# A change to a kernel

A Trainium2 kernel in Tile. Each change is traced through the code before it is run; then its result is given, and at the end why.

## The inputs

From the reference program:

~~~python
D_MODEL = 1024
BATCH = 1
SEQ = 512
DEPTH = 1
GRID_W = 64
CTX_LEN = 256
D_MIX = D_MODEL
GLA_WIDTH = D_MIX // 2
POOL_WIDTH = D_MIX - GLA_WIDTH
GLA_HEADS = 4
GLA_DV = GLA_WIDTH // GLA_HEADS
GLA_DK = GLA_DV // 2
GLA_QK = GLA_HEADS * GLA_DK
GATE_RANK = 16
GATE_NORMALIZER = 16.0
GLA_CHUNK = 64
POOL_GROUPS = 4
POOL_GC = POOL_WIDTH // POOL_GROUPS
POOL_WINDOWS = (2, 4, 8, 16)
N_EXPERTS = 32
TOP_K = 4
D_FF = D_MODEL
SWIGLU_LIMIT = 7.0
SWIGLU_ALPHA = 1.702
EXPERT_BLOCK = 128
N_MOD = 6
EPS = 1e-6
D_IN = 2 * GLA_QK + 2 * GLA_WIDTH + 2 * GATE_RANK + POOL_WIDTH
SPLIT_POINTS = (GLA_QK, 2 * GLA_QK, 2 * GLA_QK + GLA_WIDTH, 2 * GLA_QK + 2 * GLA_WIDTH,
                2 * GLA_QK + 2 * GLA_WIDTH + GATE_RANK, 2 * GLA_QK + 2 * GLA_WIDTH + 2 * GATE_RANK)
CHUNK = 64
D_MIX_2 = D_MODEL
N_GROUPS = 4
GW = D_MIX_2 // N_GROUPS
HEAD_DIM = 64
N_HEADS_GROUP = GW // HEAD_DIM
ATTN_LEFT_CHUNKS = 8
N_BAND = ATTN_LEFT_CHUNKS + 1
REL_CLIP = 256
NEG_INF = -1e30
def setup_inputs(seed=0):
    out = dict(first_inputs(seed))
    for name, value in second_inputs(seed + 1).items():
        if name != "x":
            out[name + "_2"] = value
    return out
def setup_inputs(seed=0):
    import zlib
    import numpy as np
    out = dict(_drawn_inputs(seed))
    spreads = {}
    factors = {'norm_mix_w': 3.553,
     'gla_norm_w': 6.421,
     'b_router': 20.713,
     'b_gu': 33.716,
     'b_down': 39.03,
     'attn_rel_bias_2': 2.909,
     'rwkv_w2_2': 4.448,
     'rwkv_a0_2': 2.799,
     'rwkv_ln_b_2': 5.35,
     'lru_ba_2': 64.0,
     'lru_bx_2': 41.637,
     'norm_mlp_w': 8.0}
    for name, (base, spread) in spreads.items():
        noise = np.random.default_rng([zlib.crc32(name.encode()), seed]).standard_normal(out[name].shape)
        drawn = base * np.exp(spread * noise) if base else spread * noise
        out[name] = __import__('jax').numpy.asarray(drawn.astype(out[name].dtype))
    for name, factor in factors.items():
        out[name] = (out[name] * factor).astype(out[name].dtype)
    return out
~~~

## The kernel

This version passes the check below. Parts that the changes do not touch are left out, as marked.

~~~python
from collections import deque
from contextlib import ExitStack
import numpy as np
import concourse.bass as bass
import concourse.tile as tile
from concourse import mybir
from concourse._compat import with_exitstack
F32 = mybir.dt.float32
F32R = mybir.dt.float32r
F16 = mybir.dt.float16
BF16 = mybir.dt.bfloat16
I32 = mybir.dt.int32
# ... lines 13 to 16 left out
PSUM = bass.MemoryType.PSUM
DRAM = bass.MemoryType.DRAM
P = 128
T = 512
D = 1024
KD = D // P
NT = T // P
TC = 256
NTC = TC // P
TA = T + TC
NE = 32
FF = 1024
# ... lines 29 to 34 stand in the diff
WIN2_ORDER = (2560, 2048, 1792, 2304, 768, 1536, 1024, 1280, 0, 256, 512, 2688, 2944)
SMALLS = [
    ("cvec", 16), ("b_ada", 48), ("norm_mix_w", 8), ("b_gk", 4), ("gla_norm_w", 1), ("pool_scale", 4),
    ("lb_logits", 2), ("hgrn_norm", 2), ("mu", 7), ("w0", 2), ("a0", 2),
    ("k_k", 2), ("k_a", 2), ("r_k", 2), ("ln_w", 2), ("ln_b", 2), ("conv_w", 8), ("conv_b", 2), ("ba", 2),
# ... lines 40 to 56 left out
CONSTS2 = [(f"lv{l}", 64) for l in LEVELS] + [("m_lt", 64), ("m_le", 64), ("blk", 128)]
# ... lines 58 to 63 left out
def shape_consts2():
# ... lines 65 to 71 left out
    c["blk"] = np.arange(128)[:, None] // 64 == np.arange(128)[None, :] // 64
# ... lines 73 to 81 left out
    same = (s // 64) == (t // 64)
# ... lines 83 to 94 left out
def pool_consts():
    rows, cols = T // 64, 64
    out = np.zeros((4, T, T), np.float32)
    def one(n, w):
        pos = np.arange(n)
        lo = w // 2
# ... lines 101 to 107 left out
        mc, cc = one(cols, w)
# ... lines 109 to 111 left out
def smalls_layout(i):
    def cm(v):
# ... lines 114 to 138 left out
class Ring:
    def __init__(self, nc):
        self.nc = nc
        self.free, self.live, self.limit = deque(), deque(), {}
        self.plan, self.tiles, self.issued = [], {}, 0
    def extend(self, pool, n, prefix=None):
        self.limit[id(pool)] = prefix
        for _ in range(n):
# ... lines 147 to 149 left out
    def fill(self):
        while self.issued < len(self.plan) and self.free:
            pool = self.free.popleft()
            key, shape, src = self.plan[self.issued]
# ... lines 154 to 156 left out
            t = pool.tile(shape, F32, tag="ring", name=f"w_{self.issued}")
# ... lines 158 to 161 left out
    def get(self, key):
        self.fill()
        return self.tiles[key]
    def done(self, n=1):
        for _ in range(n):
# ... lines 167 to 170 left out
def tile_blocks(ctx, tc, A, out, taps=None, stop=None):
    nc = tc.nc
    V, S, G, PE = nc.vector, nc.scalar, nc.gpsimd, nc.tensor
    uid = [0]
    def tl(pool, shape, dt=F32, tag=None, bufs=None):
        uid[0] += 1
        kw = {}
        if bufs is not None:
            kw["bufs"] = bufs
        return pool.tile(shape, dt, tag=tag, name=f"{tag}_{uid[0]}", **kw)
# ... lines 181 to 183 left out
    def mm(o, l, r, start, stop):
        PE.matmul(o, l, r, start=start, stop=stop, skip_group_check=True)
    def rsqrt(pool, y, x, scale, eps, n):
        m = tl(pool, [P, n], F32, "rsq_m", 2)
        V.tensor_scalar(m, x, scale, eps, op0=ALU.mult, op1=ALU.add)
        h = tl(pool, [P, n], I32, "rsq_h", 2)
        V.tensor_scalar(h, m.bitcast(I32), 1, None, op0=ALU.arith_shift_right)
# ... lines 191 to 199 left out
    ringp = ctx.enter_context(tc.tile_pool(name="ringp", bufs=NRING, side="right"))
# ... lines 201 to 212 left out
    def SM(n, j=None):
        a, b = SOFF[n]
        return sm[:, a:b] if j is None else sm[:, a + j:a + j + 1]
    ring = Ring(nc)
    ring.extend(ringp, NRING)
    crp = ctx.enter_context(ExitStack())
    prp = crp.enter_context(tc.tile_pool(name="prp", bufs=NFIRST, side="right", reuse_waits="tile"))
# ... lines 220 to 267 left out
    def split(pool, src, tag, bufs, shape=None):
        shape = list(shape or src.shape)
        hi = tl(pool, shape, F32R, tag + "h", bufs)
        lo = tl(pool, shape, F32R, tag + "l", bufs)
        S.copy(hi, src)
        V.tensor_tensor(lo, src, hi.bitcast(F32), op=ALU.subtract)
        return hi, lo
# ... lines 275 to 277 left out
    with ExitStack() as c1:
        ps = c1.enter_context(tc.tile_pool(name="ps1", bufs=8, space=PSUM))
        def bank(shape=None, bufs=None):
            return tl(ps, shape or [P, 512], F32, "bank")
        def ada_rest(pool, rows, half):
# ... lines 283 to 296 left out
            for q in range(4):
                pq = bank()
                mm(pq, ones, acc[:, q * 512:(q + 1) * 512], True, True)
                hs = slice((q % 2) * 512, (q % 2) * 512 + 512)
# ... lines 301 to 306 left out
        with ExitStack() as c2:
            with ExitStack() as c3:
                px = c3.enter_context(tc.tile_pool(name="px", bufs=1, side="right", reuse_waits="tile"))
# ... lines 310 to 320 left out
                for i in range(6):
                    junk = tl(pn, [P, D], BF16, "junk", 2)
                    src = xt[:, i, :] if i < NT else ct[:, i - NT, :]
# ... lines 324 to 341 left out
                for i in range(6):
                    src = xt[:, i, :] if i < NT else ct[:, i - NT, :]
# ... lines 344 to 358 left out
                pg = c2.enter_context(tc.tile_pool(name="pg", bufs=1, reuse_waits="tile"))
# ... lines 360 to 370 left out
                def wblk(a, w):
                    hi = tl(px, [P, KD, 256], F32R, "wbh", 2)
                    lo = tl(px, [P, KD, 256], F32R, "wbl", 2)
                    src = ring.get(("win", a))
# ... lines 375 to 399 left out
                hi, lo = wblk(256, 256)
                for b in range(2):
                    cm_gemm(hi, lo, b * P, XC, lambda acc, t0, n, b=b: S.copy(qk[f"k{b}"][:, t0:t0 + n], acc[:, :n]))
                for half in range(2):
                    hi, lo = wblk(512 + 256 * half, 256)
                    tm_gemm(hi, lo, [4, 5, 0, 1, 2, 3],
                            lambda acc, i, half=half: S.copy(vt[:, i, half * 256:half * 256 + 256], acc[:, :256]))
                hi, lo = wblk(0, 256)
# ... lines 408 to 410 left out
                hi, lo = wblk(1536, 128)
                cm_gemm(hi, lo, 0, XC, lambda acc, t0, n: S.copy(r_sb[:, t0:t0 + n], acc[0:32, :n]))
                for half in range(2):
                    hi, lo = wblk(1568 + 256 * half, 256)
                    tm_gemm(hi, lo, range(NT),
                            lambda acc, i, half=half: S.copy(plt[:, i, half * 256:half * 256 + 256], acc[:, :256]))
                for half in range(2):
                    hi, lo = wblk(1024 + 256 * half, 256)
# ... lines 419 to 429 left out
            pmix = c1.enter_context(tc.tile_pool(name="pmix", bufs=1, side="right", reuse_waits="tile"))
            mix = tl(pmix, [P, KD, T], F32, "mix")
            with tc.tile_pool(name="ppool", bufs=1, reuse_waits="tile") as pq_:
# ... lines 433 to 445 left out
            pl = c2.enter_context(tc.tile_pool(name="pl", bufs=1, reuse_waits="tile"))
# ... lines 447 to 451 left out
            for j in range(4):
                e = tl(pl, [P, TA], F32, f"cum{j}", 1)
                m = tl(pl, [P, TA], F32, "gm", 4)
                for (t0, n) in ((0, T), (T, TC)):
                    pz = bank()
# ... lines 457 to 472 left out
            at = [tl(pl, [P, NT, P], F32, f"at{dr}", 1) for dr in range(2)]
# ... lines 474 to 476 left out
            for pr in range(2):
                for j in (pr, 2 + pr):
# ... lines 479 to 487 left out
                    qi = tl(pl, [P, T], F32, "qi", 3)
                    dm = tl(pl, [P, T], F32, "gt2", 2)
                    kl = tl(pl, [P, TA], F32, "gm", 4)
# ... lines 491 to 502 left out
                    klt = tl(pl, [P, 6, P], F32, "klt", 2)
# ... lines 504 to 536 left out
                for hh in range(2):
                    h = 2 * pr + hh
                    rw = slice(hh * 64, hh * 64 + 64)
# ... lines 540 to 547 left out
                    po = bank()
                    first = True
                    for i in range(NT):
# ... lines 551 to 553 left out
                        first = False
# ... lines 555 to 560 left out
                    sq = tl(pl, [P, T], F32, "gt2", 2)
# ... lines 562 to 569 left out
        prow = c1.enter_context(tc.tile_pool(name="prow", bufs=1, side="right", reuse_waits="tile"))
# ... lines 571 to 574 left out
        with tc.tile_pool(name="pada", bufs=1, reuse_waits="tile") as pada:
# ... lines 576 to 580 left out
        prt = cr.enter_context(tc.tile_pool(name="prt", bufs=1, reuse_waits="tile"))
# ... lines 582 to 596 left out
        with tc.tile_pool(name="pwo", bufs=1, reuse_waits="tile") as pw:
# ... lines 598 to 629 left out
            for i in range(NT):
# ... lines 631 to 659 left out
                nm = tl(pw, [P, 1], F32, "nm", 2)
# ... lines 661 to 694 left out
            cmx = tl(pw, [P, 4], F32, "cmx")
# ... lines 696 to 703 left out
    with ExitStack() as c1:
        prg = c1.enter_context(tc.tile_pool(name="prg", bufs=NMOE, side="right", reuse_waits="tile"))
        ring.extend(prg, NMOE, ("gu", "dn"))
        pe = c1.enter_context(tc.tile_pool(name="pe", bufs=1, reuse_waits="tile"))
        ps = c1.enter_context(tc.tile_pool(name="ps2", bufs=1, space=PSUM, reuse_waits="tile"))
# ... lines 709 to 712 left out
        for n in range(3):
            braw = tl(pe, [P, FF], F32, "yout", 2)[0:NE]
            src = A["b_gu"][:, n * FF:(n + 1) * FF] if n < 2 else A["b_down"]
# ... lines 716 to 724 left out
        def tr_bank(shape=None):
# ... lines 726 to 817 left out
    with tc.If(nr > 0):
        with tc.tile_pool(name="pov", bufs=1) as pv, tc.tile_pool(name="psv", bufs=1, space=PSUM) as pz:
            pmc = tl(pv, [P, NE, NT], F16, "pmc")
            V.tensor_copy(pmc, pm16)
            with tc.For_i(0, nr, 1):
                V.tensor_scalar(pmc, pmc, -float(P), None, op0=ALU.add)
                with tc.For_i(0, NE, 1) as ev:
# ... lines 825 to 878 left out
                    pdn = tl(pz, [P, D], F32, "pdn")
# ... lines 880 to 891 left out
    if True:
        if stop == "moe":
            for nm, t_ in (("y", y_dram),):
                if taps and nm in taps:
                    nc.sync.dma_start(taps[nm], t_)
            return
    x2_dram = tl(dram, [T, D], F32, "x2_dram")
    cgo = ctx.enter_context(ExitStack())
# ... lines 900 to 905 stand in the diff
    hl_ = tl(phT, [P, KD, T], F32R, "h2l")
    def transposed(pool, bank, src, dst_h, dst_l, i):
        ts = slice(i * P, (i + 1) * P)
        for hf in range(2):
            pt = bank()
            for k in range(4):
                PE.transpose(pt[:, k * P:(k + 1) * P], src[:, (hf * 4 + k) * P:(hf * 4 + k + 1) * P], ident)
            p3 = pt.rearrange("p (k c) -> p k c", c=P)
            ks = slice(hf * 4, hf * 4 + 4)
            S.copy(dst_h[:, ks, ts], p3)
            V.tensor_tensor(dst_l[:, ks, ts], p3, dst_h[:, ks, ts].bitcast(F32), op=ALU.subtract)
    with tc.tile_pool(name="pf", bufs=1, reuse_waits="tile") as pf, \
            tc.tile_pool(name="psf", bufs=1, space=PSUM, reuse_waits="tile") as psf:
# ... lines 919 to 922 left out
        for i in range(NT):
# ... lines 924 to 946 left out
            transposed(pf, lambda: tl(psf, [P, 512], F32, "tr", 4), t, hh_, hl_, i)
    tap("h2h", hh_.bitcast(F32))
    tap("h2l", hl_.bitcast(F32))
# ... lines 950 to 952 left out
    ck = ctx.enter_context(ExitStack())
    pk = ck.enter_context(tc.tile_pool(name="pk", bufs=1, reuse_waits="tile"))
# ... lines 955 to 959 left out
    def C2(n):
        return cs2[:, COFF2[n][0]:COFF2[n][1]]
# ... lines 962 to 965 left out
    def hs(hh):
        return slice(hh * 64, hh * 64 + 64)
# ... lines 968 to 980 stand in the diff
    pwb = cwb.enter_context(tc.tile_pool(name="pwb", bufs=1, side="right", reuse_waits="tile"))
    prx = ctx.enter_context(ExitStack())
    pr = prx.enter_context(tc.tile_pool(name="prw", bufs=1, reuse_waits="tile"))
    def gemms():
        blocks = []
        for a in WIN2_ORDER:
            w = 128 if a == 2560 else 256
            for b in range(w // P):
# ... lines 989 to 1008 stand in the diff
            yield
    def received(cb, acc):
        if 14 <= cb < 21:
            j = cb - 14
# ... lines 1013 to 1019 stand in the diff
            gin[cb] = x
        elif cb in (21, 22):
            x = tl(pgo, [P, T + 3], F32, f"in{cb}")
            G.memset(x[:, 0:3], 0.0)
            S.copy(x[:, 3:T + 3], acc)
            gin[cb] = x
        else:
# ... lines 1027 to 1029 left out
            else:
                S.copy(t, acc)
            gin[cb] = t
    KAPPA = float(np.exp(-0.5))
# ... lines 1034 to 1042 stand in the diff
        bs = slice(b * P, (b + 1) * P)
        if b == 0:
            lora = tl(pw, [P, 256], F32, "lora")
            nc.scalar.dma_start(lora, A["lora"])
            gin["lora"] = lora
            S.activation(lo[0:32], lo[0:32], AF.Tanh)
            S.activation(lo[64:128], lo[64:128], AF.Sigmoid)
        lora = gin["lora"]
        sg, av = wide("sg"), wide("av")
        pz = bk()
        mm(pz, lora[0:32, bs], lo[0:32, :], True, True)
        S.activation(sg, pz, AF.Sigmoid, bias=SM("w0", b))
# ... lines 1055 to 1064 stand in the diff
        cs3 = c64(cs)
        V.tensor_tensor(phi[:, 0:7], cs3[:, 0:7, 63], cs3[:, 0:7, 31], op=ALU.subtract)
        V.tensor_tensor(phi[:, 0:7], phi[:, 0:7], cs3[:, 1:8, 31], op=ALU.add)
        S.activation(phi[:, 0:7], phi[:, 0:7], AF.Exp, scale=-KAPPA)
        ep = wide("ep")
        V.tensor_tensor(c64(ep), cs3, cs3[:, :, 31:32].broadcast_to([P, 8, 64]), op=ALU.subtract)
        V.tensor_tensor(sg, ep, sg, op=ALU.subtract)
        S.activation(sg, sg, AF.Exp, scale=-KAPPA)
        S.activation(cs, ep, AF.Exp, scale=KAPPA)
        S.activation(ep, ep, AF.Exp, scale=-KAPPA)
        while 16 + b not in gin:
            yield
        k_ = gin[16 + b]
        kk, sq = wide("kk"), wide("sq")
        S.mul(kk, k_, SM("k_k", b))
        S.activation(sq, kk, AF.Square)
        pz = bk([P, NT, 2])
        for i in range(NT):
            mm(pz[:, i], sq[:, i * P:(i + 1) * P], C2("blk")[:, 0:P:64], True, True)
        n8, r8 = tl(pw, [P, 8], F32, "n8", 2), tl(pw, [P, 8], F32, "r8", 2)
        V.tensor_scalar(n8, pz.rearrange("p n h -> p (n h)"), 1e-24, None, op0=ALU.max)
        rsqrt(pw, r8, n8, 1.0, 0.0, 8)
        yield
        V.tensor_scalar(sq, av, -1.0, SM("k_a", b), op0=ALU.add, op1=ALU.mult)
        k2 = k_
        V.scalar_tensor_tensor(k2, sq, 1.0, k_, op0=ALU.add, op1=ALU.mult)
        kt = wide("kt")
        V.tensor_tensor(kt, k2, cs, op=ALU.mult)
# ... lines 1093 to 1100 stand in the diff
                mm(pz[hs(hh), i * P:(i + 1) * P], r8[:, 2 * i + hh:2 * i + hh + 1].broadcast_to([P, 64]), ident, True, True)
        V.tensor_tensor(kk, kk, pz, op=ALU.mult)
        ar = tl(pw, [P, NT, 2, P], F32, "ar", 1)
        V.scalar_tensor_tensor(ar[:, :, 0, :], t128(kk), -1.0, t128(sg), op0=ALU.mult, op1=ALU.mult)
        V.tensor_tensor(ar[:, :, 1, :], t128(r_), t128(ep), op=ALU.mult)
        V.tensor_tensor(kk, kk, av, op=ALU.mult)
        bt = wide("bt")
        V.tensor_tensor(bt, kk, cs, op=ALU.mult)
        yield
        lb = tl(pw, [P, 2, NT, 3, 64], F32, "lb", 1)
        lk = tl(pw, [P, 2, NT, 2, 64], F32, "lk", 1)
        m2 = cs2[:, COFF2["m_lt"][0]:COFF2["m_le"][1]].rearrange("p (z c) -> p z c", z=2)
        for src, dst in ((bt, lb), (kt, lk)):
            pl4 = [bk([P, NT, 2, 64]) for _ in range(2)]
            for i in range(NT):
                for cc in range(2):
                    for hh in range(2):
                        mm(pl4[hh][hs(cc), i], src[hs(hh), i * P + cc * 64:i * P + cc * 64 + 64],
                           ar[hs(hh), i, :, hs(cc)], True, True)
# ... lines 1120 to 1123 left out
        ktm, vtm = (tl(pw, [P, NT, P], F32, n, 1) for n in ("ktm", "vtm"))
        while 18 + b not in gin:
            yield
        v_ = gin[18 + b]
        for n, src in enumerate((None, bt, kt, v_)):
            pt = bk()
            for i in range(NT):
                PE.transpose(pt[:, i * P:(i + 1) * P], ar[:, i, 0, :] if n == 0 else src[:, i * P:(i + 1) * P], ident)
            if n == 2:
                S.copy(ktm, t128(pt))
            elif n == 3:
                S.copy(vtm, t128(pt))
            else:
                pv = pt.rearrange("p (n h c) -> p h n c", h=2, c=64)
                for hh in range(2):
# ... lines 1139 to 1153 stand in the diff
                for cc in range(2):
                    mm(o[hs(cc), n], l[hs(cc), n], r[hs(cc), n], True, True)
        def nxt(l):
            nl = sq8("tA")
            V.tensor_tensor(nl, nab, lvl(l), op=ALU.mult)
            return nl
        xt_ = sq8("kt")
        V.tensor_tensor(xt_, nab, lvl(1), op=ALU.mult)
        V.tensor_tensor(xt_, xt_, C("id64").unsqueeze(1).broadcast_to([P, 8, 64]), op=ALU.add)
        nl = nxt(2)
        pt = bk([P, 8, 64])
        for n in range(8):
            for cc in range(2):
                mm(pt[hs(cc), n], xt_[hs(cc), n], C("id64")[hs(cc)], True, True)
        x_ = sq8("bt")
        S.copy(x_, pt)
        yield
        for l in (2, 4, 8, 16, 32):
            pu = bk([P, 8, 64])
            each(pu, nl, x_)
            us = sq8("tA")
            S.copy(us, pu)
# ... lines 1176 to 1178 left out
            py = bk([P, 8, 64])
            each(py, us, xt_)
            if l < 32:
                px_ = bk([P, 8, 64])
# ... lines 1183 to 1186 left out
        every = [(hh, i, cc) for i in range(NT) for hh in range(2) for cc in range(2)]
        pg_ = bk([P, 2, NT, 64])
        for hh, i, cc in every:
            mm(pg_[hs(cc), hh, i], lk[hs(cc), hh, i, 0], vtm[hs(cc), i, hs(hh)], True, True)
        S.copy(rr[:, :, :, 64:128], pg_)
        yield
        xv = xt_.rearrange("p (h n) c -> p h n c", h=2)
        pw2 = [bk([P, NT, P]) for _ in range(2)]
        for hh, i, cc in every:
            mm(pw2[hh][hs(cc), i], xv[hs(cc), hh, i], rr[hs(cc), hh, i], True, True)
        wu = tl(pw, [P, 2, NT, P], F32, "wu", 1)
        for hh in range(2):
            S.copy(wu[:, hh], pw2[hh])
        yield
        pyg = [bk([P, NT, 2, 64]) for _ in range(2)]
        for hh, i, cc in every:
            mm(pyg[cc][hs(hh), i], wu[hs(cc), hh, i, 0:64], lb[hs(cc), hh, i, 1:3], True, True)
        phh = [bk([P, NT, 64]) for _ in range(2)]
# ... lines 1205 to 1212 stand in the diff
        ph2 = phi.rearrange("p (n z) -> p n z", z=2)
        for cc in range(2):
            V.tensor_tensor(gt[:, :, cc], pyg[cc][:, :, 1], id4, op=ALU.add)
            n1 = NT - cc
            V.tensor_tensor(hp[:, 0:n1, cc], phh[cc][:, 0:n1], ph2[:, 0:n1, cc:cc + 1].broadcast_to([P, n1, 64]),
                            op=ALU.mult)
        for cc in range(2):
            V.tensor_tensor(yrt[:, :, hs(cc)], pyg[cc][:, :, 0], ar[:, :, 1, hs(cc)], op=ALU.add)
        V.memset(ms[:, 0, 0], 0.0)
        V.tensor_copy(ms[:, 0, 1], hp[:, 0, 0])
        yield
        py0 = bk([P, 2, NT, 64])
# ... lines 1225 to 1231 stand in the diff
            pc_ = bk([P, 64])
            for hh in range(2):
                mm(pc_[hs(hh)], gt[hs(hh), c // 2, c % 2], ms[hs(hh), c // 2, c % 2], True, True)
            V.scalar_tensor_tensor(ms[:, (c + 1) // 2, (c + 1) % 2], pc_, phi[:, c:c + 1], hp[:, c // 2, c % 2],
                                   op0=ALU.mult, op1=ALU.add)
            yield
        pyi = [bk([P, NT, 64]) for _ in range(2)]
        for hh, i, cc in every:
# ... lines 1240 to 1245 stand in the diff
        V.tensor_reduce(s8, y8, axis=AX.X, op=ALU.add)
        V.tensor_scalar(s8, s8, 1.0 / 64, None, op0=ALU.mult)
        V.tensor_tensor(y8, y8, s8.unsqueeze(2).broadcast_to([P, 8, 64]), op=ALU.subtract)
        sq = sq8("tA")
        S.activation(sq, y8, AF.Square)
        v8, r8 = tl(pw, [P, 8], F32, "n8", 2), tl(pw, [P, 8], F32, "r8", 2)
        V.tensor_reduce(v8, sq, axis=AX.X, op=ALU.add)
        rsqrt(pw, r8, v8, 1.0 / 64, 64e-5, 8)
        V.tensor_tensor(y8, y8, r8.unsqueeze(2).broadcast_to([P, 8, 64]), op=ALU.mult)
        yield
        pt = bk()
        for i in range(NT):
# ... lines 1258 to 1264 stand in the diff
        G.memset(lg_w, 0.0)
        for n in range(4):
            nc.scalar.dma_start(lg_w[hs(n % 2), n // 2, 0, hs(n % 2)], A["lru_wa_2"][n])
            nc.scalar.dma_start(lg_w[hs(n % 2), n // 2, 1, hs(n % 2)], A["lru_wx_2"][n])
        sp_ = tl(pw, [P, 4], F32, "sp_")
        S.activation(sp_[:, 0:2], SM("lam"), AF.Abs)
        S.activation(sp_[:, 0:2], sp_[:, 0:2], AF.Exp, scale=-1.0)
        S.activation(sp_[:, 0:2], sp_[:, 0:2], AF.Ln, bias=1.0)
        V.tensor_scalar(sp_[:, 2:4], SM("lam"), -1.0, 0.0, op0=ALU.mult, op1=ALU.max)
        V.tensor_tensor(sp_[:, 0:2], sp_[:, 0:2], sp_[:, 2:4], op=ALU.add)
        V.tensor_scalar(sp_[:, 0:2], sp_[:, 0:2], -8.0, None, op0=ALU.mult)
        for b in range(2):
            while 23 + b not in gin:
                yield
            x, g = gin[21 + b], gin[23 + b]
            cv, gr, gi, em = (tl(pw, [P, T], F32, n, 1) for n in ("cv", "gr", "gi", "em"))
            V.tensor_scalar(cv, x[:, 0:T], SM("conv_w", b), SM("conv_b", b), op0=ALU.mult, op1=ALU.add)
            for j in range(1, 4):
                V.scalar_tensor_tensor(cv, x[:, j:j + T], SM("conv_w", 2 * j + b), cv, op0=ALU.mult, op1=ALU.add)
            yield
            for z, (dst, bias) in enumerate(((gr, "ba"), (gi, "bx"))):
                pz = ba()
                mm(pz, lg_w[:, b, z, :], cv, True, True)
                S.activation(dst, pz, AF.Sigmoid, bias=SM(bias, b))
# ... lines 1289 to 1309 left out
    def hgrn(pw, lead):
        while 11 not in gin:
            yield
        lbt = tl(pw, [P, 8], F32, "lbt")
        lgt = SM("lb_logits")
        V.tensor_tensor(lbt[:, 0:2], lgt, lgt, op=ALU.subtract)
# ... lines 1316 to 1318 left out
        V.tensor_tensor(lbt[:, 2:4], lbt[:, 0:2], lbt[:, 0:2], op=ALU.subtract)
        V.tensor_scalar(lbt[:, 4:6], lbt[:, 2:4], 0.0, None, op0=ALU.max)
        V.tensor_scalar(lbt[:, 6:8], lbt[:, 4:6], -1.0, 1.0, op0=ALU.mult, op1=ALU.add)
        def wide(nm, bufs=1):
            return tl(pw, [P, T], F32, nm, bufs)
# ... lines 1324 to 1330 stand in the diff
            V.tensor_scalar(e2, e2, 3e38, lbt[:, 4 + b:5 + b], op0=ALU.min, op1=ALU.mult)
            e1s.append(e1)
            e2s.append(e2)
        for b in range(2):
            pt = ba()
            for i in range(NT):
                PE.transpose(pt[:, i * P:(i + 1) * P], gin[10 + b][:, i * P:(i + 1) * P], ident)
            S.copy(gin[10 + b], pt)
        yield
        for b in range(2):
            S.activation(e1s[b], e1s[b], AF.Ln, bias=1.0)
            S.activation(e2s[b], e2s[b], AF.Ln, bias=1.0)
# ... lines 1343 to 1349 stand in the diff
            S.activation(ky, ky, AF.Exp)
            V.tensor_tensor_scan(f, C("scan0")[:, 0:T], cm, 0.0, op0=ALU.mult, op1=ALU.add)
            S.mul(ky, ky, lbt[:, 6 + b:7 + b])
            cms.append(f)
            kys.append(ky)
            yield
        every = [(z, i, r) for i in range(NT) for z in range(2) for r in range(2)]
        def pair(b):
# ... lines 1358 to 1367 stand in the diff
                qv = q.rearrange("p (n h c) -> p n h c", h=2, c=l)
                nb = T // (2 * l)
                ref = cv[:, :, 0, l - 1:l].broadcast_to([P, nb, l])
                V.tensor_tensor(zv[:, :, 0], ref, cv[:, :, 0], op=ALU.subtract)
                V.tensor_tensor(zv[:, :, 1], cv[:, :, 1], ref, op=ALU.subtract)
# ... lines 1373 to 1375 left out
                return z, z, C2(f"lv{l}")
            nxt = ky, q, C("id64")
            for l in LEVELS + (None,):
                lk, rq, mk = nxt
                for z, i, hh in every:
                    cc = z ^ hh
                    sl = slice(i * P + cc * 64, i * P + cc * 64 + 64)
                    mm(bank[hs(cc), z, i], lk[hs(hh), sl], rq[hs(hh), sl], True, True)
# ... lines 1384 to 1386 left out
                mk = mk.bitcast(I32).unsqueeze(1).broadcast_to([P, NT, 64])
                for z in range(2):
                    V.copy_predicated(atb[:, z], mk, bank[:, z])
# ... lines 1390 to 1396 stand in the diff
            S.activation(kl, kl, AF.Exp)
            V.tensor_tensor(kl, kl, ky, op=ALU.mult)
# ... lines 1399 to 1405 stand in the diff
            S.copy(klt, t128(pt))
            yield
# ... lines 1408 to 1418 stand in the diff
                    for hh in range(2):
# ... lines 1420 to 1426 stand in the diff
                V.scalar_tensor_tensor(sv[:, (c + 1) // 2, (c + 1) % 2], sv[:, c // 2, c % 2], dec[:, c:c + 1],
                                       u[:, c // 2, c % 2], op0=ALU.mult, op1=ALU.add)
            yield
            for z, i, hh in every:
                cc = z ^ hh
                sl = slice(i * P + cc * 64, i * P + cc * 64 + 64)
                mm(bank[hs(cc), z, i], qi[hs(hh), sl], sv[hs(hh), i, cc], True, True)
            for z in range(2):
                for cc in range(2):
                    V.tensor_tensor(oh_[hs(cc), z ^ cc], bank[hs(cc), z], oh_[hs(cc), z ^ cc], op=ALU.add)
# ... lines 1437 to 1443 stand in the diff
            V.tensor_tensor(o8, o8, r8.unsqueeze(2).broadcast_to([P, 8, 64]), op=ALU.mult)
            yield
            pt = ba()
            for i in range(NT):
                PE.transpose(pt[:, i * P:(i + 1) * P], o[:, i].rearrange("p h c -> p (h c)"), ident)
            g = gin[12 + b]
            V.scalar_tensor_tensor(g, pt, SM("hgrn_norm", b), g, op0=ALU.mult, op1=ALU.mult)
# ... lines 1451 to 1453 left out
        for _ in range(lead):
            next(one)
            yield
        live = [one, two]
        while live:
            for g in list(live):
# ... lines 1460 to 1473 stand in the diff
            yield
        todo = [(i, h) for i in range(NT) for h in range(4)]
# ... lines 1476 to 1482 stand in the diff
            nm = tl(pw, [P, 3], F32, "anm", 3)
            V.tensor_reduce(nm[:, 0:1], s_[:, :n], axis=AX.X, op=ALU.max)
            V.tensor_scalar(nm[:, 0:1], nm[:, 0:1], -1.0, None, op0=ALU.mult)
            S.activation(s_[:, :n], s_[:, :n], AF.Exp, bias=nm[:, 0:1], accum_out=nm[:, 1:2])
            V.reciprocal(nm[:, 2:3], nm[:, 1:2])
            live[i, h] = s_, nm
        scores(0, 0)
        ya = None
        for t, (i, h) in enumerate(todo):
            if t + 1 < len(todo):
                scores(*todo[t + 1])
# ... lines 1494 to 1506 stand in the diff
                ya = tl(pw, [P, 256], F32, "ya", 2)
# ... lines 1508 to 1514 stand in the diff
                    S.copy(gin[z][:, i * P:(i + 1) * P], pt[:, z])
                    mixt[z] = gin[z]
    def together(*gens):
        gens = list(gens)
        while gens:
            for g in list(gens):
                for _ in range(g[1]):
                    if next(g[0], StopIteration) is StopIteration:
                        gens.remove(g)
                        break
    def first(a, rate, others):
        n = 0.0
        for _ in a:
            n += 1.0
            while n >= rate:
                n -= rate
                for o in others:
                    next(o, None)
# ... lines 1533 to 1547 stand in the diff
    if stop == "mixers":
        for k in range(KD):
            if taps:
                nc.sync.dma_start(taps["mix2"][:, k], mixt[k])
        return
    ps = ctx.enter_context(tc.tile_pool(name="ps4", bufs=8, space=PSUM, reuse_waits="tile"))
    def bk(shape=None):
        return tl(ps, shape or [P, 512], F32, "b", 8)
    with ExitStack() as c1:
        pmh = c1.enter_context(tc.tile_pool(name="pmh", bufs=1, reuse_waits="tile"))
        mh = tl(pmh, [P, KD, T], F32R, "m2h")
        ml = tl(pmh, [P, KD, T], F32R, "m2l")
        for k in range(KD):
            S.copy(mh[:, k, :], mixt[k])
            V.tensor_tensor(ml[:, k, :], mixt[k], mh[:, k, :].bitcast(F32), op=ALU.subtract)
        h3h, h3l = mh, ml
        cgo.close()
        po_ = c1.enter_context(tc.tile_pool(name="po", bufs=1, reuse_waits="tile"))
        x3 = tl(po_, [P, NT, D], F32, "x3")
        with tc.tile_pool(name="pp", bufs=1, reuse_waits="tile") as pw:
# ... lines 1568 to 1573 left out
            for nh in range(2):
                for j in range(2):
                    wo.append(split(pw, ring.get(("wout2", nh, j)), "w2o", 4))
                    ring.done()
            def project(i):
                ts = slice(i * P, (i + 1) * P)
                acc = [bk() for _ in range(2)]
# ... lines 1581 to 1614 left out
        pm = c1.enter_context(tc.tile_pool(name="pm", bufs=1, reuse_waits="tile"))
# ... lines 1616 to 1618 left out
        for q in range(NQ):
            dh = tl(pm, [P, 4, T], F32R, "dh", 2)
            dl = tl(pm, [P, 4, T], F32R, "dl", 2)
            for z in range(2):
                src = ring.get(("w1", q, z))
# ... lines 1624 to 1638 left out
            for z in range(2):
                src = ring.get(("w2", q, z))
# ... lines 1641 to 1695 left out
~~~

## The check

Each version is built for the chip and then run in the instruction-level simulator with its race detector on. The run must end, and the outputs must be finite and agree with the reference within bounds. A version can fail by a data race, a semaphore race, a deadlock, NaN or inf, wrong values, a read of memory that it has not written, or a refusal by the build. The simulator fills memory that was never written with NaN and refuses most reads of bytes that still belong to an earlier tile. Tile gives a tile its slot at its first write; tiles of one tag take their slots in the order in which the code first writes them, while other ready work may be reordered; a deadlock over slots is found when the kernel is built.

## Change 1, to the kernel above

~~~diff
--- before.py
+++ after.py
@@ -29,6 +29,7 @@
 NRING = 2
 NFIRST = 4
 GEMM_RATE = 1.5
+NTA = 5
 NEX = NE
 NMOE = 10
 NHI = 3
@@ -900,6 +901,7 @@
     pgo = cgo.enter_context(tc.tile_pool(name="pgo", bufs=1, side="right", reuse_waits="tile"))
     cmx = ctx.enter_context(ExitStack())
     phg = cmx.enter_context(tc.tile_pool(name="phg", bufs=1, side="right", reuse_waits="tile"))
+    patn = cmx.enter_context(tc.tile_pool(name="patn", bufs=1, side="right", reuse_waits="tile"))
     cph = ctx.enter_context(ExitStack())
     phT = cph.enter_context(tc.tile_pool(name="phT", bufs=1, side="right", reuse_waits="tile"))
     hh_ = tl(phT, [P, KD, T], F32R, "h2h")
@@ -968,13 +970,13 @@
     psm = ctx.enter_context(ExitStack())
     ps = psm.enter_context(tc.tile_pool(name="ps3", bufs=1, space=PSUM, reuse_waits="tile"))
     def bk(shape=None):
-        return tl(ps, shape or [P, 512], F32, "r", 3)
+        return tl(ps, shape or [P, 512], F32, "r", 2)
     pgm = ctx.enter_context(ExitStack())
     psg = pgm.enter_context(tc.tile_pool(name="psg", bufs=1, space=PSUM, reuse_waits="tile"))
     def bg(shape=None):
         return tl(psg, shape or [P, 512], F32, "g", 2)
     def ba(shape=None):
-        return tl(ps, shape or [P, 512], F32, "a", 1)
+        return tl(ps, shape or [P, 512], F32, "a", 2)
     psA = tl(ps, [P, 2, 2, 256], F32, "h", 1)
     gin = {}
     cwb = ctx.enter_context(ExitStack())
@@ -989,20 +991,34 @@
                 blocks.append((a, b, b == w // P - 1))
         def prepared(n):
             a, b, last = blocks[n]
-            h, l = split(pwb, ring.get(("win2", a))[:, :, b * P:(b + 1) * P], "wb", 2)
+            src = ring.get(("win2", a))
+            r = []
+            for z in range(2):
+                r.append(split(pwb, src[:, 4 * z:4 * z + 4, b * P:(b + 1) * P], "wb", 3))
+                yield r
             if last:
                 ring.done()
-            return h, l
-        cur = prepared(0)
+        def halves():
+            for n in range(len(blocks)):
+                yield from prepared(n)
+        ahead = halves()
+        queue = deque()
+        def more():
+            r = next(ahead, None)
+            if r is not None:
+                queue.append(r[-1])
+        more()
+        more()
         for n, (a, b, _) in enumerate(blocks):
-            h, l = cur
             acc = bg()
             for k in range(KD):
-                mm(acc, h[:, k, :], hh_[:, k, :], k == 0, False)
-                mm(acc, h[:, k, :], hl_[:, k, :], False, False)
-                mm(acc, l[:, k, :], hh_[:, k, :], False, k == KD - 1)
-                if k == 1 and n + 1 < len(blocks):
-                    cur = prepared(n + 1)
+                if k % 4 == 0:
+                    h, l = queue.popleft()
+                mm(acc, h[:, k % 4, :], hh_[:, k, :], k == 0, False)
+                mm(acc, h[:, k % 4, :], hl_[:, k, :], False, False)
+                mm(acc, l[:, k % 4, :], hh_[:, k, :], False, k == KD - 1)
+                if k % 4 == 1:
+                    more()
                 if k % 2 and k < KD - 1:
                     yield
             received(a // P + b, acc)
@@ -1013,7 +1029,7 @@
             pc = tl(pr, [P, T + 1], F32, "pc", 2)
             G.memset(pc[:, 0:1], 0.0)
             S.copy(pc[:, 1:T + 1], acc)
-            d = tl(pr, [P, T], F32, "tA", 6)
+            d = tl(pr, [P, T], F32, "tA", NTA)
             V.tensor_tensor(d, pc[:, 0:T], pc[:, 1:T + 1], op=ALU.subtract)
             x = tl(pr, [P, T], F32, f"xs{j}")
             V.scalar_tensor_tensor(x, d, SM("mu", j), pc[:, 1:T + 1], op0=ALU.mult, op1=ALU.add)
@@ -1034,9 +1050,9 @@
     def rwkv(b):
         pw = pr
         def wide(nm):
-            if nm in ("bt", "kt", "bv", "gv"):
+            if nm in ("bt", "kt"):
                 return tl(pw, [P, T], F32, nm, 1)
-            return tl(pw, [P, T], F32, "tA", 6)
+            return tl(pw, [P, T], F32, "tA", NTA)
         while 20 not in gin:
             yield
         lo = gin[20]
@@ -1055,10 +1071,6 @@
         pz = bk()
         mm(pz, lora[32:64, bs], lo[32:64, :], True, True)
         S.activation(av, pz, AF.Sigmoid, bias=SM("a0", b))
-        gv = wide("gv")
-        pz = bk()
-        mm(pz, lora[64:128, bs], lo[64:128, :], True, True)
-        S.copy(gv, pz)
         cs = wide("cs")
         V.tensor_tensor_scan(cs, C("scan0")[:, 0:T], sg, 0.0, op0=ALU.mult, op1=ALU.add)
         phi = tl(pw, [P, 8], F32, "phi", 2)
@@ -1093,8 +1105,6 @@
         while 14 + b not in gin:
             yield
         r_ = gin[14 + b]
-        bv = wide("bv")
-        V.scalar_tensor_tensor(bv, r_, SM("r_k", b), k2, op0=ALU.mult, op1=ALU.mult)
         pz = bk()
         for i in range(NT):
             for hh in range(2):
@@ -1139,15 +1149,11 @@
                     S.copy(rr[:, hh, :, 0:64] if n == 0 else lb[:, hh, :, 2, :], pv[:, hh])
             if n == 1:
                 yield
-        pz = bk()
-        mm(pz, C2("blk"), bv, True, True)
-        V.tensor_tensor(bv, pz, v_, op=ALU.mult)
-        S.activation(bv, bv, AF.Identity, bias=SM("ln_b", b))
         nab = lb.rearrange("p h n z c -> p (h n) z c")[:, :, 0, :]
         def lvl(l):
             return C2(f"lv{l}").unsqueeze(1).broadcast_to([P, 8, 64])
         def sq8(nm, bufs=1):
-            t = tl(pw, [P, T], F32, nm, 6 if nm == "tA" else bufs)
+            t = tl(pw, [P, T], F32, nm, NTA if nm == "tA" else bufs)
             return t.rearrange("p (n c) -> p n c", c=64)
         def each(o, l, r):
             for n in range(8):
@@ -1205,8 +1211,8 @@
         for hh, i, cc in every:
             mm(phh[cc][hs(hh), i], lb[hs(cc), hh, i, 2], wu[hs(cc), hh, i, 64:128], True, False)
             mm(phh[cc][hs(hh), i], ktm[hs(cc), i, hs(hh)], vtm[hs(cc), i, hs(hh)], False, True)
-        yrt = tl(pw, [P, NT, P], F32, "tA", 6)
-        gt = tl(pw, [P, NT, 2, 64], F32, "tA", 6)
+        yrt = tl(pw, [P, NT, P], F32, "tA", NTA)
+        gt = tl(pw, [P, NT, 2, 64], F32, "tA", NTA)
         hp = tl(pw, [P, NT, 2, 64], F32, "bt", 1)
         ms = tl(pw, [P, NT, 2, 64], F32, "kt", 1)
         id4 = C("id64").unsqueeze(1).broadcast_to([P, NT, 64])
@@ -1225,7 +1231,7 @@
         for hh, i, cc in every:
             mm(py0[hs(cc), hh, i], lb[hs(cc), hh, i, 1], wu[hs(cc), hh, i, 64:128], True, False)
             mm(py0[hs(cc), hh, i], lk[hs(cc), hh, i, 1], vtm[hs(cc), i, hs(hh)], False, True)
-        y = tl(pw, [P, NT, 2, 64], F32, "tA", 6)
+        y = tl(pw, [P, NT, 2, 64], F32, "tA", NTA)
         yh = y.rearrange("p n h c -> p h n c")
         S.copy(yh, py0)
         for c in range(1, 7):
@@ -1240,6 +1246,13 @@
             mm(pyi[hh][hs(cc), i], yrt[hs(hh), i, hs(cc)], ms[hs(hh), i, cc], True, True)
         for hh in range(2):
             V.tensor_tensor(y[:, :, hh], pyi[hh], y[:, :, hh], op=ALU.add)
+        yield
+        bv = wide("bv")
+        V.scalar_tensor_tensor(bv, r_, SM("r_k", b), k2, op0=ALU.mult, op1=ALU.mult)
+        pz = bk()
+        mm(pz, C2("blk"), bv, True, True)
+        V.tensor_tensor(bv, pz, v_, op=ALU.mult)
+        S.activation(bv, bv, AF.Identity, bias=SM("ln_b", b))
         yield
         y8 = y.rearrange("p n h c -> p (n h) c")
         s8 = tl(pw, [P, 8], F32, "n8", 2)
@@ -1258,7 +1271,9 @@
             PE.transpose(pt[:, i * P:(i + 1) * P], y[:, i].rearrange("p h c -> p (h c)"), ident)
         m = mixt[4 + b]
         V.scalar_tensor_tensor(m, pt, SM("ln_w", b), bv, op0=ALU.mult, op1=ALU.add)
-        V.tensor_tensor(m, m, gv, op=ALU.mult)
+        pz = bk()
+        mm(pz, lora[64:128, bs], lo[64:128, :], True, True)
+        V.tensor_tensor(m, pz, m, op=ALU.mult)
         yield
     def lru(pw):
         lg_w = tl(pw, [P, 2, 2, P], F32, "lg_w")
@@ -1324,7 +1339,7 @@
         cms, kys, e1s, e2s = [], [], [], []
         for b in range(2):
             f = gin[8 + b]
-            e1, e2 = wide("e1", 2), wide("e2", 2)
+            e1, e2 = wide(f"hz{b}", 2), wide(f"hz{b}", 2)
             S.activation(e1, f, AF.Abs)
             S.activation(e1, e1, AF.Exp, scale=-1.0)
             S.activation(e2, f, AF.Exp, scale=-1.0)
@@ -1343,7 +1358,7 @@
         yield
         for b in range(2):
             f, e1, e2 = gin[8 + b], e1s[b], e2s[b]
-            cm, ky = wide("cm", 2), wide("ky", 2)
+            cm, ky = wide(f"cm{b}"), wide(f"ky{b}")
             V.scalar_tensor_tensor(cm, f, 0.0, e1, op0=ALU.min, op1=ALU.subtract)
             V.tensor_tensor(ky, cm, f, op=ALU.subtract)
             V.tensor_tensor(cm, cm, e2, op=ALU.add)
@@ -1358,10 +1373,10 @@
             q, cm, ky = gin[6 + b], cms[b], kys[b]
             itm = t128(gin[10 + b])
             bank = psA[:, :, b].rearrange("p z (n c) -> p z n c", c=64)
-            atb = tl(pw, [P, 2, NT, 64], F32, "hat", 2)
+            atb = tl(pw, [P, 2, NT, 64], F32, f"hat{b}", 1)
             G.memset(atb, 0.0)
             def scaled(l):
-                z = tl(pw, [P, T], F32, "hz", 4)
+                z = wide(f"hz{b}", 2)
                 zv = z.rearrange("p (n h c) -> p n h c", h=2, c=l)
                 cv = cm.rearrange("p (n h c) -> p n h c", h=2, c=l)
                 kv = ky.rearrange("p (n h c) -> p n h c", h=2, c=l)
@@ -1390,7 +1405,7 @@
                 if l != LEVELS[-1]:
                     yield
             cm3 = c64(cm)
-            qi, kl = wide("e1", 2), wide("e2", 2)
+            qi, kl = wide(f"hz{b}", 2), wide(f"hz{b}", 2)
             S.activation(qi, cm, AF.Exp)
             V.tensor_tensor(qi, qi, q, op=ALU.mult)
             V.tensor_tensor(c64(kl), cm3[:, :, 63:64].broadcast_to([P, 8, 64]), cm3, op=ALU.subtract)
@@ -1399,7 +1414,7 @@
             dec = tl(pw, [P, 8], F32, "hdec", 2)
             S.activation(dec, cm3[:, :, 63], AF.Exp)
             yield
-            klt = tl(pw, [P, NT, P], F32, "cm", 2)
+            klt = tl(pw, [P, NT, P], F32, f"cm{b}", 1)
             pt = ba()
             for i in range(NT):
                 PE.transpose(pt[:, i * P:(i + 1) * P], kl[:, i * P:(i + 1) * P], ident)
@@ -1408,11 +1423,11 @@
             pa = ba([P, 2, NT, 64])
             for z, i, cc in every:
                 mm(pa[hs(cc), z ^ cc, i], atb[hs(cc), z, i], itm[hs(cc), i, hs(z ^ cc)], True, True)
-            o = wide("ky", 2).rearrange("p (n h c) -> p n h c", h=2, c=64)
+            o = gin[8 + b].rearrange("p (n h c) -> p n h c", h=2, c=64)
             oh_ = o.rearrange("p n h c -> p h n c")
             S.copy(oh_, pa)
             yield
-            u = tl(pw, [P, NT, 2, 64], F32, "hz", 4)
+            u = tl(pw, [P, NT, 2, 64], F32, f"hat{b}", 1)
             for cc in range(2):
                 pu = ba([P, NT, 64])
                 for i in range(NT):
@@ -1420,7 +1435,7 @@
                         mm(pu[hs(hh), i], klt[hs(cc), i, hs(hh)], itm[hs(cc), i, hs(hh)], True, True)
                 S.copy(u[:, :, cc], pu)
                 yield
-            sv = tl(pw, [P, NT, 2, 64], F32, "hz", 4)
+            sv = tl(pw, [P, NT, 2, 64], F32, f"ky{b}", 1)
             V.memset(sv[:, 0, 0], 0.0)
             V.tensor_copy(sv[:, 0, 1], u[:, 0, 0])
             for c in range(1, 7):
@@ -1437,7 +1452,7 @@
             yield
             o8 = o.rearrange("p n h c -> p (n h) c")
             s8, r8 = tl(pw, [P, 8], F32, "hs8", 2), tl(pw, [P, 8], F32, "hr8", 2)
-            sq = wide("e1", 2).rearrange("p (n c) -> p n c", c=64)
+            sq = wide(f"hat{b}").rearrange("p (n c) -> p n c", c=64)
             S.activation(sq, o8, AF.Square)
             V.tensor_reduce(s8, sq, axis=AX.X, op=ALU.add)
             rsqrt(pw, r8, s8, 1.0 / 64, 1e-6, 8)
@@ -1460,14 +1475,14 @@
                 if next(g, StopIteration) is StopIteration:
                     live.remove(g)
                 yield
-    def attn(pw, bt):
+    def attn(pw):
         strip = tl(pw, [P, 4, T], F32, "strip")
         nc.scalar.dma_start(strip, A["relb"])
         G.memset(strip[0:64, :, 448:512], -1e30)
         while 5 not in gin:
             yield
         for z in range(2):
-            pt = bt()
+            pt = ba()
             for i in range(NT):
                 PE.transpose(pt[:, i * P:(i + 1) * P], gin[4 + z][:, i * P:(i + 1) * P], ident)
             S.copy(gin[4 + z], pt)
@@ -1476,7 +1491,7 @@
         live = {}
         def scores(i, h):
             n = (i + 1) * P
-            pS = bt()
+            pS = ba()
             mm(pS[:, :n], gin[h // 2][hs(h % 2), i * P:(i + 1) * P], gin[2 + h // 2][hs(h % 2), 0:n], True, True)
             s_ = tl(pw, [P, T], F32, "asc", 2)
             V.scalar_tensor_tensor(s_[:, :n], pS[:, :n], 0.125, strip[:, h, T - n:T], op0=ALU.mult, op1=ALU.add)
@@ -1494,13 +1509,13 @@
             yield
             s_, nm = live.pop((i, h))
             n = (i + 1) * P
-            pt = bt()
+            pt = ba()
             for j in range(i + 1):
                 PE.transpose(pt[:, j * P:(j + 1) * P], s_[:, j * P:(j + 1) * P], ident)
-            eT = tl(pw, [P, T], F32, "aeT", 2)
+            eT = tl(pw, [P, T], F32, "aeT", 1)
             S.copy(eT[:, :n], pt[:, :n])
             yield
-            po = bt([P, 64])
+            po = ba([P, 64])
             for j in range(i + 1):
                 mm(po, eT[:, j * P:(j + 1) * P], gin[4 + h // 2][:, j * P + (h % 2) * 64:j * P + (h % 2) * 64 + 64], j == 0, j == i)
             if h == 0:
@@ -1508,7 +1523,7 @@
             S.activation(ya[:, h * 64:h * 64 + 64], po, AF.Copy, scale=nm[:, 2:3])
             yield
             if h == 3:
-                pt = bt([P, 2, P])
+                pt = ba([P, 2, P])
                 for z in range(2):
                     PE.transpose(pt[:, z], ya[:, z * P:(z + 1) * P], ident)
                 for z in range(2):
@@ -1533,15 +1548,13 @@
     def both():
         yield from rwkv(0)
         yield from rwkv(1)
-    rw, hg = both(), hgrn(phg, 0)
-    first(gemms(), GEMM_RATE, (rw, hg, hg))
+    rw, hg, at = both(), hgrn(phg, 0), attn(patn)
+    first(gemms(), GEMM_RATE, (rw, hg, at))
     cwb.close()
     cph.close()
     pgm.close()
-    with tc.tile_pool(name="patn", bufs=1, side="right", reuse_waits="tile") as patn, \
-            tc.tile_pool(name="plru", bufs=1, side="right", reuse_waits="tile") as plru, \
-            tc.tile_pool(name="pst", bufs=1, space=PSUM, reuse_waits="tile") as pst:
-        together((rw, 1), (hg, 2), (attn(patn, lambda shape=None: tl(pst, shape or [P, 512], F32, "t", 2)), 1), (lru(plru), 1))
+    with tc.tile_pool(name="plru", bufs=1, side="right", reuse_waits="tile") as plru:
+        together((rw, 1), (hg, 2), (at, 1), (lru(plru), 1))
     cmx.close()
     prx.close()
     psm.close()
~~~

### Trace

1. The hunks, in order.
   - `NTA = 5` is added. `patn` becomes a right-side pool opened before `phT`.
   - PSUM: tag "r" goes from 3 to 2, tag "a" from 1 to 2. "h" and "g" stay.
   - `gemms`: weights are split in halves of 4 k-tiles, "wb" has 3 buffers, and a queue is fed by `more()`.
   - `received` and `rwkv`: tag "tA" goes from 6 to `NTA`. Tags "bv" and "gv" disappear. `bv` becomes a late "tA" tile, and the gate product is now read from PSUM.
   - `hgrn`: tags e1, e2, cm, ky, hz, hat become `hz{b}`, `cm{b}`, `ky{b}`, `hat{b}`. `o` now lies in `gin[8 + b]`.
   - `attn`: it uses `ba`, "aeT" has 1 buffer, and it runs beside the gemms.
   - The driver: `first(gemms(), GEMM_RATE, (rw, hg, at))`, and pool "pst" is gone.

2. PSUM banks. `psA` is [P,2,2,256] fp32, 4 KiB, 2 banks. With "r" 2, "a" 2 and "g" 2 that makes 8 banks, which is the trn2 total. After `pgm.close()` nothing new is opened. This fits.

3. SBUF growth. `patn` holds strip at 8 KiB, asc 2 x 2 KiB, aeT 2 KiB, ya 2 x 1 KiB and a few bytes of `anm`, about 16 KiB. Against it, "wb" goes from 2 x 2 x 4 KiB = 16 KiB to 3 x 2 x 2 KiB = 12 KiB. "gv", "bv" and one "tA" give 6 KiB. e1 and e2 give 8 KiB. That is 18 KiB saved where these pools coexist. The full total cannot be formed, but growth does not exceed saving there.

4. The queue in `gemms`. Two `more()` calls come first. At k=0 one half is popped, at k=1 one is fetched, at k=4 one is popped, at k=5 one is fetched. The third "wb" slot takes the fetched half while two are held, and a half is released after its last matmul. For the last block the halves are already queued, and the first extra `more()` resumes the generator past its second yield, running `ring.done()`. Every pop finds an entry: 2N halves, 2N pops. Since `h[:, k % 4, :]` for k=4 is the second half's first tile, the indices are right.

5. "r" with 2 slots at `pyg` and `phh`. Four tiles are named and two slots exist. Do the `phh` matmuls wait for ever? Readers of `pyg` are the `gt` and `yrt` adds; neither needs `phh`. Only `hp` needs it, and the `hp` operations stand between them in code, so the other ready adds must be moved ahead. Three slots for four tiles already required some reordering. This is possible but not the strongest point.

6. "tA" with 5 slots in `rwkv(0)`. The rule is `if nm in ("bt", "kt")` own tag, otherwise `tl(pw, [P, T], F32, "tA", NTA)`. First writes in code order:
   - `sg`: `S.activation(sg, pz, AF.Sigmoid, ...)`, tile 1.
   - `av`: `S.activation(av, pz, ...)`, tile 2.
   - `cs`: the scan, tile 3.
   - `ep`: `V.tensor_tensor(c64(ep), cs3, ...)`, tile 4.
   - `kk`: `S.mul(kk, k_, SM("k_k", b))`, tile 5.
   - `sq`: `S.activation(sq, kk, AF.Square)`, tile 6.

   Can one of the first five be released before `sq` is written? Each last reader:
   - `sg` is read by `V.scalar_tensor_tensor(ar[:, :, 0, :], t128(kk), -1.0, t128(sg), ...)`, after `V.tensor_tensor(kk, kk, pz, op=ALU.mult)`. That `pz` is built from `r8`, `r8` from `n8`, and `n8` from matmuls whose stationary operand is `sq`. It needs `sq`.
   - `av` is read by `V.tensor_scalar(sq, av, ...)` and by `V.tensor_tensor(kk, kk, av, ...)`. Both need `sq`.
   - `cs` is read by `V.tensor_tensor(bt, kk, cs, ...)` with the normalised `kk`. It needs `sq`.
   - `kk` is read by the Square itself, by the multiply with `pz`, and last by `V.tensor_tensor(bt, kk, cs, ...)`. It needs `sq`.
   - `ep` is last read by `V.tensor_tensor(ar[:, :, 1, :], t128(r_), t128(ep), ...)`. This does not read `sq`, only `r_ = gin[14 + b]` and `ep`, and it writes the tile `ar`.

7. Could `ep` be the escape, by reordering the `ar[:, :, 1]` write? It needs `gin[14]`, written in `received(14)` from `d = tl(pr, [P, T], F32, "tA", NTA)`. Is `d` of block 14 first written before or after `sq` in code? `WIN2_ORDER` begins 2560, 2048, 1792: column blocks 20, 16, 17, 14. `gemms` yields at k=1, 3, 5 and after `received`, four per block, so block 20 arrives by yield 4, 16 by yield 8, 17 by yield 12, 14 by yield 16. `first` with rate 1.5 steps the others at yields 2, 3, 5, 6, 8, 9, 11, 12 and so on. At yield 5 `rwkv(0)` finds `gin[20]`, traces `sg`, `av`, `cs`, `ep` (no yield is printed between them) and stops at `while 16 + b not in gin`. At yield 8 block 16 is present, so `kk` and `sq` are traced. Any hidden yield (the only unprinted line there is the one just before the `pz` for `av`, if at all) shifts this by one step, to yield 9, still well before yield 16. So `d` of block 14 follows `sq` in the first-write order of tag "tA".

8. The cycle therefore closes. `sq` waits for a slot among `sg`, `av`, `cs`, `ep`, `kk`. Four of these wait for a result of `sq`. The fifth, `ep`, waits for `gin[14]`, which waits for its `d`, which must take a "tA" slot after `sq`. Tiles of one tag are first written in code order, so no reordering breaks it. The earlier `d` tiles (blocks 20 and 16) are released once `x` is written, so they neither help nor hurt.

9. Does 6 in the passing code resolve the same count? Six live tiles fit six slots. `sq` is then last read by `V.scalar_tensor_tensor(k2, sq, 1.0, k_, ...)`, needing only `av` and `gin[16]`, so it frees its slot for `d` of blocks 17 and 14. The count agrees with 6 exactly and disagrees with 5.

10. `hgrn`. `cms.append(f)` makes `cm` in `pair` the tile `gin[8 + b]`. `o` overwrites it with `S.copy(oh_, pa)`. The last reads of `cm` are for `kl` and `dec`, both traced before, so the write waits for them. `klt` takes the slot of the scratch `cm{b}`, dead after the scan. `u` takes `hat{b}` after `pa` has read `atb`. `sv` takes `ky{b}` after `kl` was multiplied by `ky`. `hz{b}` with two slots carries the current and the next scaled tile, then `qi` and `kl`. These close.

11. `bv` moved late reads `r_`, `k2` and `v_`, which are still in their own `gin` tiles. `V.tensor_tensor(m, pz, m, ...)` has one PSUM input, which the Trainium skill's PSUM page permits for VectorE. `attn` reads each "a" tile directly after writing it, so two slots suffice.

12. Weighing. The "tA" cycle of steps 6 to 8 holds on every schedule and is met while slots are assigned, before any value is computed. The "r" point of step 5 is only possible and comes later in the same generator. The forecast is a slot deadlock found at build.

Verdict before the run: it deadlocks (chance of passing: 4 in 100).

### Result

The version deadlocked.

~~~text
DeadlockException: Deadlock detected!
Tile pc_2741_14435 (needed by I-14436, InstMemset from kernel.py::1030) is waiting for a slot of tag 'pc' of pool 'prw' (bufs=2); all of that tag's slots are held by pc_2718_14317, pc_2726_14357.
Tile tA_2704_14251 (needed by I-14253, InstActivation from kernel.py::1092) is waiting for a slot of tag 'tA' of pool 'prw' (bufs=5); all of that tag's slots are held by tA_2691_14201, tA_2692_14202, tA_2695_14209, tA_2697_14215, tA_2703_14250.
Tile g_2759_14521 (needed by I-14522, InstMatmult from kernel.py::186) is waiting for a slot of tag 'g' of pool 'psg' (bufs=2); all of that tag's slots are held by g_2729_14364, g_2746_14462.
Tile wbh_2768_14582 (needed by I-14584, InstTensorCopy from kernel.py::273) is waiting for a slot of tag 'wbh' of pool 'pwb' (bufs=3); all of that tag's slots are held by wbh_2747_14469, wbh_2752_14490, wbh_2760_14530.
Tile w_427_14755 (needed by I-14756, InstDMACopy from kernel.py::159) is waiting for a slot of tag 'ring' of pool 'ringp' (bufs=2); all of that tag's slots are held by w_425_14371, w_426_14528.
If the tiles on a line above must be live at the same time, raise bufs= for their tag or give some of them another tag.
  line 1705, in kernel: with tile.TileContext(nc) as tc:
~~~

## Trying a fix

Steps 6 to 8 found it: `tA_2704_14251` is `sq`, wanted by the Square at line 1092; the five holders are `sg`, `av`, `cs`, `ep`, `kk`. The `pc`, `g`, `wbh` and `ring` lines queue behind. The idle "kt" and "bt" slots can carry `sq` and `kk`.

~~~diff
--- before.py
+++ after.py
@@ -1088,5 +1088,5 @@
             yield
         k_ = gin[16 + b]
-        kk, sq = wide("kk"), wide("sq")
+        kk, sq = wide("bt"), wide("kt")
         S.mul(kk, k_, SM("k_k", b))
         S.activation(sq, kk, AF.Square)
@@ -1115,5 +1115,5 @@
         V.tensor_tensor(ar[:, :, 1, :], t128(r_), t128(ep), op=ALU.mult)
         V.tensor_tensor(kk, kk, av, op=ALU.mult)
-        bt = wide("bt")
+        bt = kk
         V.tensor_tensor(bt, kk, cs, op=ALU.mult)
         yield
~~~

Only `sg`, `av`, `cs` and `ep` then hold "tA", leaving a fifth slot for each short-lived `d`. `sq` is dead once `k2` is written, before `kt` takes its slot; `bt` overwrites `kk` in place at its last use. No space is added and `NTA` stays 5. The remaining risk is a second fault the deadlock hid, in the "r" and "a" banks or the renamed `hgrn` tags; the printed orders of those close, so passing is likely. Chance of passing: 82 in 100.

The patched version passed the check.

The pass confirms that moving `kk` and `sq` out of "tA" cures the deadlock with `NTA` still 5; the patched version was not run on a chip. The two edits were not run apart. It adds two waits: in `rwkv(1)` `kk` and `sq` must wait for the "bt" and "kt" slots that `hp` and `ms` of `rwkv(0)` hold. The rest of the change stays.

## Why change 1 failed

The check's text gives the rule: tiles of one tag are first written in code order, so no reordering lets `d` of block 14 pass `sq`, although `sq` needs a slot that only `gin[14]` would free. Before the change, the sixth "tA" slot held `sq`, and its release let `d` proceed.

On a chip. The build stops while the instructions are being ordered, so no program exists and nothing reaches a chip.

The trace in hindsight. The forecast of a slot deadlock at build was right, and steps 6 to 8 decided it.

Three small errors:
- Step 7, "the only unprinted line there is the one just before the `pz`": the lines from `bs` to the `cs3` line are all printed and contiguous, with no yield, so no shift exists.
- Step 9, "needing only `av` and `gin[16]`": the overwrite of `sq` must also wait for the norm matmuls that read it.
- Step 2, "nothing new is opened": `ps4` opens later, after `psm.close()`.

Step 5's possible "r" fault did not occur: the patched version keeps "r" at 2 and passes.

To carry over. When a shared tag loses a slot or gains a tile, list its live tiles at the first write of each, and ask what each holder's last reader needs. A cycle closes when every holder's last reader waits for the tile that wants the slot, or for a producer that takes the same tag after it in code order; one holder that can be released without either breaks it.
